# Sharing the attention KV-page loads between the sync queue and the gpsimd queue

A Trainium2 kernel in raw Bass, reviewed for correctness before it was run.

## The reference

~~~python
import functools
import jax, jax.numpy as jnp
from jax import lax
import numpy as np
D_MODEL = 1024
BATCH = 1
SEQ = 256
DEPTH = 1
DEC_BATCH = 8
DEC_SEQ = 8
PAST_LEN = 1024
PAGE_SIZE = 128
ATT_HEADS = 8
ATT_KV_HEADS = 2
HEAD_DIM = 64
ROPE_DIM = HEAD_DIM // 4
ROPE_THETA = 500000.0
IDX_HEADS = 8
IDX_DIM = 64
IDX_ROPE_DIM = IDX_DIM // 4
TOPK_MAX = 256
Q_BLOCK = 128
RET_HEADS = 8
RET_DK = 64
RET_DV = 128
RET_THETA = 10000.0
RET_CHUNK = 128
N_EXPERTS = 32
TOP_K = 4
D_FF = D_MODEL
SWIGLU_LIMIT = 7.0
SWIGLU_ALPHA = 1.702
MOE_BLOCK = 128
NORM_EPS = 1e-6
GN_EPS = 1e-5
ATT_OUT = ATT_HEADS * HEAD_DIM
RET_OUT = RET_HEADS * RET_DV
IN_SPLITS = (ATT_HEADS * HEAD_DIM, ATT_KV_HEADS * HEAD_DIM, ATT_KV_HEADS * HEAD_DIM,
             IDX_HEADS * IDX_DIM, IDX_DIM, IDX_HEADS,
             RET_HEADS * RET_DK, RET_HEADS * RET_DK, RET_OUT, RET_OUT,
             D_MODEL, D_MODEL)
D_IN = sum(IN_SPLITS)
kernel_name = 'hybrid_dsa_retention_moe_step'
def _rmsnorm(x, g):
    xf = x.astype(jnp.float32)
    y = xf * lax.rsqrt(jnp.mean(xf * xf, axis=-1, keepdims=True) + NORM_EPS)
    return (y * g.astype(jnp.float32)).astype(x.dtype)
def _rope(x, pos, rot_dim, theta):
    half = rot_dim // 2
    inv = theta ** (-jnp.arange(half, dtype=jnp.float32) * (2.0 / rot_dim))
    ang = pos.astype(jnp.float32)[:, None] * inv[None, :]
    cos = jnp.cos(ang)[:, None, :]
    sin = jnp.sin(ang)[:, None, :]
    xr = x[..., :rot_dim].astype(jnp.float32)
    x1, x2 = xr[..., :half], xr[..., half:]
    rot = jnp.concatenate([x1 * cos - x2 * sin, x2 * cos + x1 * sin], axis=-1).astype(x.dtype)
    return jnp.concatenate([rot, x[..., rot_dim:]], axis=-1)
def _index_scores(iq, ik, iw):
    dots = jnp.einsum('bthi,bsi->bths', iq, ik, preferred_element_type=jnp.float32) * (IDX_DIM ** -0.5)
    w = iw.astype(jnp.float32) * (IDX_HEADS ** -0.5)
    return jnp.einsum('bths,bth->bts', jax.nn.relu(dots), w)
def _sparse_attend(q, k_sel, v_sel, valid):
    b, t, h, d = q.shape
    qg = q.reshape(b, t, ATT_KV_HEADS, h // ATT_KV_HEADS, d)
    s = jnp.einsum('btjgd,btnjd->btjgn', qg, k_sel, preferred_element_type=jnp.float32) * (HEAD_DIM ** -0.5)
    s = jnp.where(valid[:, :, None, None, :], s, -jnp.inf)
    p = jax.nn.softmax(s, axis=-1).astype(v_sel.dtype)
    o = jnp.einsum('btjgn,btnjd->btjgd', p, v_sel)
    return o.reshape(b, t, h * d)
def _dsa_prompt(q, k, v, iq, ik, iw):
    b, s = q.shape[:2]
    topk = min(TOPK_MAX, s // 4)
    nb = s // Q_BLOCK
    key_pos = jnp.arange(s)
    gather = jax.vmap(lambda a, i: a[i])
    def block(args):
        qb, iqb, iwb, qpos = args
        scores = _index_scores(iqb, ik, iwb)
        causal = key_pos[None, None, :] <= qpos[None, :, None]
        scores = jnp.where(causal, scores, -jnp.inf)
        _, idx = lax.top_k(scores, topk)
        valid = idx <= qpos[None, :, None]
        return _sparse_attend(qb, gather(k, idx), gather(v, idx), valid)
    to_blocks = lambda a: a.reshape(b, nb, Q_BLOCK, *a.shape[2:]).swapaxes(0, 1)
    out = lax.map(block, (to_blocks(q), to_blocks(iq), to_blocks(iw), jnp.arange(s).reshape(nb, Q_BLOCK)))
    return out.swapaxes(0, 1).reshape(b, s, ATT_OUT)
def _dsa_sample(q, k, v, iq, ik, iw, cache_k, cache_v, cache_ik, page_table):
    db, t = q.shape[:2]
    n_pages = PAST_LEN // PAGE_SIZE
    n_keys = PAST_LEN + t
    topk = min(TOPK_MAX, n_keys // 4)
    ik_past = cache_ik[page_table].reshape(db, n_pages * PAGE_SIZE, IDX_DIM)
    ik_all = jnp.concatenate([ik_past, ik.astype(ik_past.dtype)], axis=1)
    scores = _index_scores(iq, ik_all, iw)
    qpos = PAST_LEN + jnp.arange(t)
    causal = jnp.arange(n_keys)[None, None, :] <= qpos[None, :, None]
    scores = jnp.where(causal, scores, -jnp.inf)
    _, idx = lax.top_k(scores, topk)
    valid = idx <= qpos[None, :, None]
    in_past = idx < PAST_LEN
    pidx = jnp.minimum(idx, PAST_LEN - 1)
    phys_page = jnp.take_along_axis(page_table, (pidx // PAGE_SIZE).reshape(db, -1), axis=1).reshape(idx.shape)
    phys_row = phys_page * PAGE_SIZE + pidx % PAGE_SIZE
    nidx = jnp.clip(idx - PAST_LEN, 0, t - 1)
    gather = jax.vmap(lambda a, i: a[i])
    flat_k = cache_k.reshape(-1, ATT_KV_HEADS, HEAD_DIM)
    flat_v = cache_v.reshape(-1, ATT_KV_HEADS, HEAD_DIM)
    sel = in_past[..., None, None]
    k_sel = jnp.where(sel, flat_k[phys_row], gather(k, nidx).astype(flat_k.dtype))
    v_sel = jnp.where(sel, flat_v[phys_row], gather(v, nidx).astype(flat_v.dtype))
    return _sparse_attend(q, k_sel.astype(q.dtype), v_sel.astype(q.dtype), valid)
def _ret_log_gamma():
    return jnp.log(1.0 - 2.0 ** (-5.0 - jnp.arange(RET_HEADS, dtype=jnp.float32)))
def _retention_chunk(state, q, k, v, log_gamma):
    c = q.shape[1]
    i = jnp.arange(c, dtype=jnp.float32)
    diff = i[:, None] - i[None, :]
    decay = jnp.where(diff >= 0, jnp.exp(jnp.maximum(diff, 0.0)[None] * log_gamma[:, None, None]), 0.0)
    qf = q.astype(jnp.float32)
    kf = k.astype(jnp.float32) * (RET_DK ** -0.5)
    vf = v.astype(jnp.float32)
    scores = jnp.einsum('bihd,bjhd->bhij', qf, kf) * decay[None]
    o = jnp.einsum('bhij,bjhv->bihv', scores, vf)
    q_decay = jnp.exp((i + 1.0)[:, None] * log_gamma[None, :])
    o = o + jnp.einsum('bihd,bhdv->bihv', qf * q_decay[None, :, :, None], state)
    k_decay = jnp.exp((c - 1.0 - i)[:, None] * log_gamma[None, :])
    new_state = (state * jnp.exp(c * log_gamma)[None, :, None, None]
                 + jnp.einsum('bjhd,bjhv->bhdv', kf * k_decay[None, :, :, None], vf))
    return new_state, o
def _retention_prompt(q, k, v):
    b, s = q.shape[:2]
    nc = s // RET_CHUNK
    lg = _ret_log_gamma()
    to_chunks = lambda a: a.reshape(b, nc, RET_CHUNK, *a.shape[2:]).swapaxes(0, 1)
    s0 = jnp.zeros((b, RET_HEADS, RET_DK, RET_DV), jnp.float32)
    s_final, o = lax.scan(lambda st, xs: _retention_chunk(st, xs[0], xs[1], xs[2], lg), s0,
                          (to_chunks(q), to_chunks(k), to_chunks(v)))
    return o.swapaxes(0, 1).reshape(b, s, RET_HEADS, RET_DV), s_final
def _retention_sample(q, k, v, state):
    new_state, o = _retention_chunk(state.astype(jnp.float32), q, k, v, _ret_log_gamma())
    return o, new_state
def _head_groupnorm(o):
    mu = jnp.mean(o, axis=-1, keepdims=True)
    var = jnp.mean(jnp.square(o - mu), axis=-1, keepdims=True)
    return (o - mu) * lax.rsqrt(var + GN_EPS)
def _moe(h, w_router, b_router, w_gate_up, b_gate_up, w_down, b_down):
    lead = h.shape[:-1]
    x = h.reshape(-1, D_MODEL)
    n_tok = x.shape[0]
    logits = jnp.einsum('td,de->te', x, w_router, preferred_element_type=jnp.float32) + b_router.astype(jnp.float32)
    top_val, top_idx = lax.top_k(logits, TOP_K)
    gates = jax.nn.softmax(top_val, axis=-1)
    n_asg = n_tok * TOP_K
    e_f = top_idx.reshape(-1)
    tok_f = jnp.arange(n_asg, dtype=jnp.int32) // TOP_K
    w_f = gates.reshape(-1)
    order = jnp.argsort(e_f)
    e_s, tok_s, w_s = e_f[order], tok_f[order], w_f[order]
    counts = jnp.bincount(e_f, length=N_EXPERTS)
    padded = (counts + MOE_BLOCK - 1) // MOE_BLOCK * MOE_BLOCK
    start = jnp.cumsum(counts) - counts
    pend = jnp.cumsum(padded)
    pstart = pend - padded
    dest = pstart[e_s] + jnp.arange(n_asg) - start[e_s]
    n_blocks = -(-n_asg // MOE_BLOCK) + N_EXPERTS
    n_rows = n_blocks * MOE_BLOCK
    row_tok = jnp.zeros((n_rows,), jnp.int32).at[dest].set(tok_s)
    row_w = jnp.zeros((n_rows,), jnp.float32).at[dest].set(w_s)
    blk_expert = jnp.minimum(jnp.searchsorted(pend, jnp.arange(n_blocks) * MOE_BLOCK, side='right'), N_EXPERTS - 1)
    def expert_block(args):
        toks, e = args
        gu = x[toks] @ w_gate_up[e] + b_gate_up[e]
        g = jnp.minimum(gu[:, :D_FF], SWIGLU_LIMIT)
        u = jnp.clip(gu[:, D_FF:], -SWIGLU_LIMIT, SWIGLU_LIMIT)
        act = (u + 1.0) * (g * jax.nn.sigmoid(SWIGLU_ALPHA * g))
        return act @ w_down[e] + b_down[e]
    out = lax.map(expert_block, (row_tok.reshape(n_blocks, MOE_BLOCK), blk_expert))
    out = out.reshape(n_rows, D_MODEL).astype(jnp.float32) * row_w[:, None]
    y = jax.ops.segment_sum(out, row_tok, num_segments=n_tok)
    return y.astype(h.dtype).reshape(*lead, D_MODEL)
def _layer(x, c, pos, attend, retain, g_mix, g_ffn, w_ada, b_ada, w_in, w_pa, w_pb, w_o,
           w_router, b_router, w_gate_up, b_gate_up, w_down, b_down):
    b, s, _ = x.shape
    mod = (jnp.einsum('bd,de->be', jax.nn.silu(c), w_ada) + b_ada)[:, None, :]
    sh1, sc1, gt1, sh2, sc2, gt2 = jnp.split(mod, 6, axis=-1)
    h = _rmsnorm(x, g_mix) * (1.0 + sc1) + sh1
    z = jnp.einsum('bsd,de->bse', h, w_in)
    q, k, v, iq, ik, iw, rq, rk, rv, rg, ga, gb = jnp.split(z, np.cumsum(IN_SPLITS)[:-1].tolist(), axis=-1)
    q = _rope(q.reshape(b, s, ATT_HEADS, HEAD_DIM), pos, ROPE_DIM, ROPE_THETA)
    k = _rope(k.reshape(b, s, ATT_KV_HEADS, HEAD_DIM), pos, ROPE_DIM, ROPE_THETA)
    v = v.reshape(b, s, ATT_KV_HEADS, HEAD_DIM)
    iq = _rope(iq.reshape(b, s, IDX_HEADS, IDX_DIM), pos, IDX_ROPE_DIM, ROPE_THETA)
    ik = _rope(ik.reshape(b, s, 1, IDX_DIM), pos, IDX_ROPE_DIM, ROPE_THETA)[:, :, 0]
    rq = _rope(rq.reshape(b, s, RET_HEADS, RET_DK), pos, RET_DK, RET_THETA)
    rk = _rope(rk.reshape(b, s, RET_HEADS, RET_DK), pos, RET_DK, RET_THETA)
    rv = rv.reshape(b, s, RET_HEADS, RET_DV)
    a_out = attend(q, k, v, iq, ik, iw)
    r_out, r_state = retain(rq, rk, rv)
    r_out = _head_groupnorm(r_out).reshape(b, s, RET_OUT).astype(x.dtype) * jax.nn.silu(rg)
    merged = jax.nn.sigmoid(ga) * (a_out @ w_pa) + jax.nn.sigmoid(gb) * (r_out @ w_pb)
    x = x + gt1 * (merged @ w_o)
    h2 = _rmsnorm(x, g_ffn) * (1.0 + sc2) + sh2
    x = x + gt2 * _moe(h2, w_router, b_router, w_gate_up, b_gate_up, w_down, b_down)
    return x, (k, v, ik, r_state)
def setup_inputs(seed: int = 0) -> dict:
    key = jax.random.key(seed)
    ks = jax.random.split(key, 26)
    f32 = jnp.float32
    nrm = lambda kk, shape, scale: scale * jax.random.normal(kk, shape, f32)
    n_pages = PAST_LEN // PAGE_SIZE
    n_used = DEC_BATCH * n_pages
    n_pool = n_used + max(1, n_used // 4)
    page_table = jax.random.permutation(ks[7], n_pool)[:n_used].reshape(DEC_BATCH, n_pages).astype(jnp.int32)
    return {
        'x_prompt': nrm(ks[0], (BATCH, SEQ, D_MODEL), 1.0),
        'x_sample': nrm(ks[1], (DEC_BATCH, DEC_SEQ, D_MODEL), 1.0),
        'cache_k': nrm(ks[2], (DEPTH, n_pool, PAGE_SIZE, ATT_KV_HEADS, HEAD_DIM), 1.0),
        'cache_v': nrm(ks[3], (DEPTH, n_pool, PAGE_SIZE, ATT_KV_HEADS, HEAD_DIM), 1.0),
        'cache_ik': nrm(ks[4], (DEPTH, n_pool, PAGE_SIZE, IDX_DIM), 1.0),
        'state_ret': nrm(ks[5], (DEPTH, DEC_BATCH, RET_HEADS, RET_DK, RET_DV), 0.3),
        'page_table': page_table,
        'c_prompt': nrm(ks[6], (BATCH, D_MODEL), 1.0),
        'c_sample': nrm(ks[8], (DEC_BATCH, D_MODEL), 1.0),
        'norm_mix_g': 1.0 + nrm(ks[9], (DEPTH, D_MODEL), 0.01),
        'norm_ffn_g': 1.0 + nrm(ks[10], (DEPTH, D_MODEL), 0.01),
        'norm_final_g': 1.0 + nrm(ks[11], (D_MODEL,), 0.01),
        'w_ada': nrm(ks[12], (DEPTH, D_MODEL, 6 * D_MODEL), 0.5 * D_MODEL ** -0.5),
        'b_ada': nrm(ks[13], (DEPTH, 6 * D_MODEL), 0.01),
        'w_in': nrm(ks[14], (DEPTH, D_MODEL, D_IN), D_MODEL ** -0.5),
        'w_branch_a': nrm(ks[15], (DEPTH, ATT_OUT, D_MODEL), ATT_OUT ** -0.5),
        'w_branch_b': nrm(ks[16], (DEPTH, RET_OUT, D_MODEL), RET_OUT ** -0.5),
        'w_out': nrm(ks[17], (DEPTH, D_MODEL, D_MODEL), D_MODEL ** -0.5),
        'w_router': nrm(ks[18], (DEPTH, D_MODEL, N_EXPERTS), D_MODEL ** -0.5),
        'b_router': nrm(ks[19], (DEPTH, N_EXPERTS), 0.01),
        'w_gate_up': nrm(ks[20], (DEPTH, N_EXPERTS, D_MODEL, 2 * D_FF), D_MODEL ** -0.5),
        'b_gate_up': nrm(ks[21], (DEPTH, N_EXPERTS, 2 * D_FF), 0.01),
        'w_down': nrm(ks[22], (DEPTH, N_EXPERTS, D_FF, D_MODEL), D_FF ** -0.5),
        'b_down': nrm(ks[23], (DEPTH, N_EXPERTS, D_MODEL), 0.01),
    }
def reference(x_prompt, x_sample, cache_k, cache_v, cache_ik, state_ret, page_table, c_prompt, c_sample,
              norm_mix_g, norm_ffn_g, norm_final_g, w_ada, b_ada, w_in, w_branch_a, w_branch_b, w_out,
              w_router, b_router, w_gate_up, b_gate_up, w_down, b_down):
    pos_p = jnp.arange(x_prompt.shape[1])
    pos_s = PAST_LEN + jnp.arange(x_sample.shape[1])
    hp, hs = x_prompt, x_sample
    k_p, v_p, ik_p, r_p = [], [], [], []
    k_s, v_s, ik_s, r_s = [], [], [], []
    for l in range(DEPTH):
        lw = (norm_mix_g[l], norm_ffn_g[l], w_ada[l], b_ada[l], w_in[l], w_branch_a[l], w_branch_b[l], w_out[l],
              w_router[l], b_router[l], w_gate_up[l], b_gate_up[l], w_down[l], b_down[l])
        hp, (kk, vv, ii, rr) = _layer(hp, c_prompt, pos_p, _dsa_prompt, _retention_prompt, *lw)
        k_p.append(kk); v_p.append(vv); ik_p.append(ii); r_p.append(rr)
        attend_s = functools.partial(_dsa_sample, cache_k=cache_k[l], cache_v=cache_v[l],
                                     cache_ik=cache_ik[l], page_table=page_table)
        retain_s = functools.partial(_retention_sample, state=state_ret[l])
        hs, (kk, vv, ii, rr) = _layer(hs, c_sample, pos_s, attend_s, retain_s, *lw)
        k_s.append(kk); v_s.append(vv); ik_s.append(ii); r_s.append(rr)
    y_prompt = _rmsnorm(hp, norm_final_g)
    y_sample = _rmsnorm(hs, norm_final_g)
    return (y_prompt, y_sample, jnp.stack(k_p), jnp.stack(v_p), jnp.stack(ik_p), jnp.stack(r_p),
            jnp.stack(k_s), jnp.stack(v_s), jnp.stack(ik_s), jnp.stack(r_s))
_drawn_inputs = setup_inputs
def setup_inputs(seed=0):
    import zlib
    import numpy as np
    out = dict(_drawn_inputs(seed))
    spreads = {}
    factors = {'norm_mix_g': 3.977,
     'norm_ffn_g': 3.512,
     'norm_final_g': 32.015,
     'b_router': 4.116,
     'b_gate_up': 8.0,
     'b_down': 59.28}
    for name, (base, spread) in spreads.items():
        noise = np.random.default_rng([zlib.crc32(name.encode()), seed]).standard_normal(out[name].shape)
        drawn = base * np.exp(spread * noise) if base else spread * noise
        out[name] = __import__('jax').numpy.asarray(drawn.astype(out[name].dtype))
    for name, factor in factors.items():
        out[name] = (out[name] * factor).astype(out[name].dtype)
    return out
~~~

## The kernel before

This version passed the check below.

Parts that the change does not touch are left out, as marked.

~~~python
from contextlib import ExitStack
import numpy as np
import concourse.bass as bass
from concourse import mybir
F32 = mybir.dt.float32
BF16 = mybir.dt.bfloat16
I32 = mybir.dt.int32
U32 = mybir.dt.uint32
ALU = mybir.AluOpType
ACT = mybir.ActivationFunctionType
AX = mybir.AxisListType
P = 128
D = 1024
KT = D // P
SEQ = 256
DB, DS = 8, 8
NS = DB * DS
NPOOL = 80
PAST, PAGE = 1024, 128
NPAGES = PAST // PAGE
PAIRS = DB // 2
KEYS = PAST + DS
NE, TOPK, DFF = 32, 4, 1024
TOK = (P, P, NS)
NTOK = SEQ + NS
BANK = 512
EPS, GN_EPS = 1e-6, 1e-5
ATT_SCALE = 64 ** -0.5
NEG = -1.0e30
TAKEN = -3.0e38
CQ, CK, CV, CIQ, CIK, CIW, CRQ, CRK, CRV, CRG, CGA, CGB, DIN = (
    0, 512, 640, 768, 1280, 1344, 1352, 1864, 2376, 3400, 4424, 5448, 6472)
NZT = 13
LASTW = DIN - 12 * BANK
CAP = 64
XBLK = (NTOK * TOPK) // (CAP + 1)
NBLK = NE + XBLK
PIECES = ((0, 0), (2, 0), (0, 1), (1, 0), (1, 1))
def lg():
    return np.log(1.0 - 2.0 ** (-5.0 - np.arange(8, dtype=np.float64)))
def constants():
# ... lines 42 to 55 left out
    t["selp"] = np.tile(((r % 32 == 0) | (r == 9))[:, None], (1, P))
# ... lines 57 to 62 left out
    t["qdecs"] = np.tile(np.exp((np.arange(DS) + 1.0)[None, :] * lg()[:, None]).reshape(1, -1), (P, 1))
# ... lines 64 to 66 left out
    t["gchunk"] = gc
    bm = np.zeros((P, DB))
    bm[:NS] = np.arange(NS)[:, None] // DS == np.arange(DB)
    t["bm"] = bm
    dm = np.zeros((P, DS))
# ... lines 72 to 85 left out
    t["iota"] = np.tile(np.arange(CAP)[None, :], (P, 1))
# ... lines 87 to 95 left out
CONST_AT, CONST = constants()
# ... lines 97 to 110 left out
def kern(nc, a):
    with ExitStack() as ctx:
        def sb(name, words, dt=F32):
            return ctx.enter_context(nc.sbuf_tensor(name, [P, words], dt))
        def sem(name):
            return ctx.enter_context(nc.semaphore(name))
# ... lines 117 to 124 left out
        rep_b = sb("rep_b", 512, BF16)
        pt = sb("pt", DB * NPAGES, I32)
        ps = ctx.enter_context(nc.psum_tensor("ps", [P, 8 * BANK], F32))
        def const(name):
# ... lines 129 to 154 left out
        iwx, iwcol = scr(4236, 64), scr(4300, 8)
        vnew = scr(4308, 1024).rearrange("p (b n) -> p b n", b=DB)
        ikn = [scr(5332 + 1024 * s, 1024).rearrange("p (n j d) -> p n j d", n=NPAGES, j=2) for s in range(2)]
        ikT = [scr(7380 + KEYS * s, KEYS) for s in range(2)]
        rel_s = scr(9444, KEYS)
        rel_p = [scr(12288, 1024).rearrange("p (h n) -> p h n", h=8), scr(13312, 2048).rearrange("p (h n) -> p h n", h=8)]
        aT3 = aT[:, :].rearrange("p (c n) -> p c n", c=4)
        kvn = [scr(at, 2048).rearrange("p (n d) -> p n d", n=NPAGES) for at in (5332, 9444, 12288, 14336)]
        kT = [scr(7380 + KEYS * s, KEYS) for s in range(2)]
        p_s = scr(0, KEYS)
# ... lines 165 to 211 left out
        S = actT[:, 2304:2496].rearrange("p (t n) -> p t n", t=3)
# ... lines 213 to 223 left out
        ss_done, var_done, rstd_done = sem("ss_done"), sem("var_done"), sem("rstd_done")
        dve_step = sem("dve_step")
        h_done, hT_ready, hT_done = sem("h_done"), sem("hT_ready"), sem("hT_done")
        z_done = sem("z_done")
        o_sem, sa_tr, so_done = sem("o_sem"), sem("sa_tr"), sem("so_done")
        pt_here = sem("pt_here")
        ik_here = [sem("ik_here0"), sem("ik_here1")]
        ikd_done, qk_roped = sem("ikd_done"), sem("qk_roped")
        tr_done, tr_act, tr_dve = sem("tr_done"), sem("tr_act"), sem("tr_dve")
        iwx_done, iw_mm, iw_done = sem("iwx_done"), sem("iw_mm"), sem("iw_done")
        pdot_done, prel_done, psc_done, pcap_done = sem("pdot_done"), sem("prel_done"), sem("psc_done"), sem("pcap_done")
        ikt_tr, ikt_done, sdot_done, srel_done, ssel_done = (
            sem("ikt_tr"), sem("ikt_done"), sem("sdot_done"), sem("srel_done"), sem("ssel_done"))
        ssc_done, pmask_raw, masks_done = sem("ssc_done"), sem("pmask_raw"), sem("masks_done")
        rep_done = sem("rep_done")
        kv_here = [sem(f"kv_here{i}") for i in range(4)]
        vnew_here = sem("vnew_here")
        rot_done, pool_step = sem("rot_done"), sem("pool_step")
        psc2_done, pmx_done, pexp_done, pp_done = sem("psc2_done"), sem("pmx_done"), sem("pexp_done"), sem("pp_done")
        ppt_tr, ppt_done, ppv_done, pa_done = sem("ppt_tr"), sem("ppt_done"), sem("ppv_done"), sem("pa_done")
        kt_tr, kt_done, ssc2_done, smx_done, sexp_done = (
            sem("kt_tr"), sem("kt_done"), sem("ssc2_done"), sem("smx_done"), sem("sexp_done"))
        spt_tr, spt_done, spv_done, sa_done = sem("spt_tr"), sem("spt_done"), sem("spv_done"), sem("sa_done")
        partb_done, gates_done = sem("partb_done"), sem("gates_done")
        ya_mm, ya_done, yb_done = sem("ya_mm"), sem("ya_done"), sem("yb_done")
        kvo, dec_here, st_here, b2_here = sem("kvo"), sem("dec_here"), sem("st_here"), sem("b2_here")
        r_tr, r_ops, r_kT, r_sc, r_sT, r_o, r_gn = (sem(n) for n in ("r_tr", "r_ops", "r_kT", "r_sc", "r_sT", "r_o", "r_gn"))
        rkd_done, r_st, r_s1, gn_var, km_done, ns_mm, ns_done, st_scaled, retp_done = (sem(n) for n in (
            "rkd_done", "r_st", "r_s1", "gn_var", "km_done", "ns_mm", "ns_done", "st_scaled", "retp_done"))
        rows_tr, rows_done, tb_mm, tb_out = sem("rows_tr"), sem("rows_done"), sem("tb_mm"), sem("tb_out")
        gb_sig, x1_done, ss2_done = sem("gb_sig"), sem("x1_done"), sem("ss2_done")
        gf_here, rw_here, h2_done = sem("gf_here"), sem("rw_here"), sem("h2_done")
        lg_mm, m0_done, ex_done, selm_done, pos_mm, gate_done = (sem(n) for n in (
            "lg_mm", "m0_done", "ex_done", "selm_done", "pos_mm", "gate_done"))
        gT_tr, gT_done, ainit_mm, g2_mm, g2_done, late_here, bias_here, flag_done = (sem(n) for n in (
            "gT_tr", "gT_done", "ainit_mm", "g2_mm", "g2_done", "late_here", "bias_here", "flag_done"))
        chunk_here = [sem(f"chunk_here{k}") for k in range(12)]
        chunk_used = sem("chunk_used")
        s_done, sg_done, ebuf_done, x_mm, xg_done, xt_tr, xt_done = (sem(n) for n in (
            "s_done", "sg_done", "ebuf_done", "x_mm", "xg_done", "xt_tr", "xt_done"))
        sgt_tr, sgt_done, g_done, u_done, sig_done, act_done, at_tr, at_done, y_done, cmb_mm, acc_done = (sem(n) for n in (
            "sgt_tr", "sgt_done", "g_done", "u_done", "sig_done", "act_done", "at_tr", "at_done", "y_done", "cmb_mm", "acc_done"))
        ssf_done, yf_done, mul_done, fin_step = sem("ssf_done"), sem("yf_done"), sem("mul_done"), sem("fin_step")
        w_ada = a["w_ada"].rearrange("(k p) n -> p k n", p=P)
        w_in = a["w_in"].rearrange("(k p) n -> p k n", p=P)
        block = ctx.enter_context(nc.Block())
        @block.sync
        def _(sp):
            for i in range(4):
                if i >= 2:
                    sp.wait_ge(tile_done, i - 1)
                sp.dma_start(wt[i % 2], w_ada[:, :, i * BANK:(i + 1) * BANK]).then_inc(w_here[i % 2], 16)
            def load_z_tiles(first, last):
                with sp.Fori(first, last) as it:
                    for s in range(2):
                        sp.wait_ge(tile_done, it * 2 + (3 + s))
                        sp.dma_start(wt[s], w_in[:, :, bass.ds(it * 1024 + s * BANK, BANK)]).then_inc(w_here[s], 16)
            def load_index_keys(b):
                if b == 0:
                    sp.wait_ge(pt_here, 16)
                if b >= 2:
                    sp.wait_ge(ikt_tr, 2 * (b - 1))
                for n in range(NPAGES):
                    page = sp.value_load(pt[0:1, b * NPAGES + n:b * NPAGES + n + 1], min_val=0, max_val=NPOOL - 1)
                    src = a["cache_ik"][bass.ds(page, 1)].rearrange("a s d -> (a s) d")
                    sp.dma_start(ikn[b % 2][:, n, :, :], src.unsqueeze(1).broadcast_to([P, 2, 64])).then_inc(
                        ik_here[b % 2], 16)
            load_z_tiles(0, 1)
            sp.wait_ge(hT_ready, 6)
            load_index_keys(0)
            load_index_keys(1)
            load_z_tiles(1, 4)
            for b in range(2, DB):
                load_index_keys(b)
            load_z_tiles(4, 6)
            sp.wait_ge(tile_done, 15)
            sp.dma_start(wt[0][:, :, 0:LASTW], w_in[:, :, 12 * BANK:DIN]).then_inc(w_here[0], 16)
            def load_tile(n, src, dst=None):
                sp.wait_ge(tile_done, n - 1)
                sp.dma_start(wt[n % 2] if dst is None else dst, src).then_inc(w_here[n % 2], 16)
            def load_attention_keys(b):
                if b == 0:
                    sp.wait_ge(ikt_tr, 2 * DB)
                if b == 1:
                    sp.wait_ge(ssel_done, PAIRS)
                if b == 2:
                    sp.wait_ge(ppv_done, 2)
                if b >= 4:
                    sp.wait_ge(spv_done, (b - 4) // 2 + 1)
                for n in range(NPAGES):
                    page = sp.value_load(pt[0:1, b * NPAGES + n:b * NPAGES + n + 1], min_val=0, max_val=NPOOL - 1)
                    sp.dma_start(kvn[b % 4][:, n, :], a["cache_kv"][bass.ds(page, 1)].rearrange("a s d -> (a s) d")).then_inc(
                        kv_here[b % 4], 16)
            for b in range(DB):
                sp.dma_start(vnew[0:DS, b, :], z3[b * DS:(b + 1) * DS, 2, CV:CIQ]).then_inc(vnew_here, 16)
            load_attention_keys(0)
            load_attention_keys(1)
            for b in range(DB):
                load_tile(17 + b, w_ada[:, :, (4 + b) * BANK:(5 + b) * BANK])
                if b == 1:
                    load_attention_keys(2)
                    load_attention_keys(3)
                if b >= 2 and b + 2 < DB:
                    load_attention_keys(b + 2)
            outs = 0
            for dst, c0, c1 in (("k", CK, CV), ("v", CV, CIQ), ("ik", CIK, CIW)):
                sp.dma_start(a[dst + "_prompt"].rearrange("(t p) n -> p t n", p=P), z3[:, 0:2, c0:c1]).then_inc(kvo, 16)
                sp.dma_start(a[dst + "_sample"], z3[0:NS, 2, c0:c1]).then_inc(kvo, 16)
            sp.wait_ge(kvo, 96)
            sp.wait_ge(ssc2_done, PAIRS)
            sp.dma_start(dec_a, a["dec_p"][:, 0:768]).then_inc(dec_here, 16)
            sp.dma_start(dec_b, a["dec_p"][:, 768:1024]).then_inc(dec_here, 16)
            sp.dma_start(qdec_p, a["qdec_p"]).then_inc(dec_here, 16)
            sp.dma_start(dec_s, a["dec_s"]).then_inc(dec_here, 16)
            sp.wait_ge(partb_done, DB)
            for i in range(8):
                sp.dma_start(partB[i][9:10, :], a["b_ada"][:, (4 + i) * BANK:(5 + i) * BANK]).then_inc(b2_here, 16)
            wta = ring[:, 4096:8192].rearrange("p (c n) -> p c n", c=4)
            load_tile(25, a["w_branch_a"].rearrange("(c p) n -> p c n", p=P), wta)
            sp.wait_ge(spv_done, PAIRS)
            for b in range(DB):
                sp.dma_start(state[64 * (b % 2):64 * (b % 2) + 64, b // 2, :, :],
                             a["state"][b].rearrange("h d v -> d h v")).then_inc(st_here, 16)
            w_b = a["w_branch_b"].rearrange("(k p) n -> p k n", p=P)
            w_o = a["w_out"].rearrange("(k p) n -> p k n", p=P)
            load_tile(26, w_b[:, :, 0:BANK])
            sp.dma_start(wr, a["w_router"].rearrange("(k p) e -> p k e", p=P)).then_inc(rw_here, 16)
            load_tile(27, w_b[:, :, BANK:D])
            sp.dma_start(br, a["b_router"].partition_broadcast(P)).then_inc(rw_here, 16)
            sp.dma_start(gffn, a["norm_ffn_g"].partition_broadcast(P)).then_inc(gf_here, 16)
            sp.wait_ge(retp_done, 1)
            sp.dma_start(a["ret_prompt"].rearrange("(c j) d v -> (j d) c v", j=2), s1).then_inc(kvo, 16)
            for b in range(DB):
                sp.wait_ge(ns_done, b // 2 + 1)
                sp.dma_start(a["ret_sample"][b].rearrange("h d v -> d h v"),
                             state[64 * (b % 2):64 * (b % 2) + 64, b // 2, :, :]).then_inc(kvo, 16)
            load_tile(28, w_o[:, :, 0:BANK])
            load_tile(29, w_o[:, :, BANK:D])
            sp.wait_ge(kvo, 16 * (7 + DB))
            def chunk(e, k):
                if k < 8:
                    return sp.dma_start(ring3[k], a["w_gate_up"][bass.ds(e, 1), k * P:(k + 1) * P, :].rearrange(
                        "a p n -> (a p) n")).then_inc(chunk_here[k], 16)
                r = (k - 8) * 256
                return sp.dma_start(ring3[k].rearrange("p (i n) -> p i n", i=2),
                                    a["w_down"][bass.ds(e, 1), r:r + 256, :].rearrange(
                                        "a (i p) n -> p (a i) n", p=P)).then_inc(chunk_here[k], 16)
            for k in range(8):
                chunk(0, k)
# ... lines 373 to 387 left out
            sp.wait_ge(flag_done, 1)
            more = sp.value_load(pt[0:1, 0:1], min_val=0, max_val=XBLK)
            with sp.If(more > 0):
                sp.wait_ge(flag_done, 2)
                with sp.Fori(0, XBLK) as i:
                    e = sp.value_load(pt[0:1, bass.ds(i + 8, 1)], min_val=0, max_val=NE - 1)
                    for k in range(12):
                        sp.wait_ge(chunk_used, i * 12 + (12 * NE + k - 11))
                        chunk(e, k)
            for t in range(3):
                sp.wait_ge(yf_done, t + 1)
                dst = a["y_prompt"][t * P:(t + 1) * P, :] if t < 2 else a["y_sample"]
                sp.dma_start(dst, x3[0:TOK[t], t, :]).then_inc(o_sem, 16)
            sp.wait_ge(o_sem, 48)
        @block.gpsimd
        def _(pool):
            nc.gpsimd.memset(st[:, :], 1.0).then_inc(zeroed, 1)
            pool.wait_ge(g_here, 32)
            for b in range(DB):
                nc.gpsimd.tensor_scalar(rep_b[0:NS, b * NS:(b + 1) * NS], const("rept")[0:NS], const("bm")[0:NS, b:b + 1],
                                        None, ALU.mult).then_inc(rep_done, 1)
            for t in range(2):
                w = (t + 1) * P
                pool.wait_ge(psc_done, t + 1)
                nc.gpsimd.affine_select(out=sc_p[:, t, 0:w], in_=sc_p[:, t, 0:w], compare_op=ALU.is_ge, fill=NEG,
                                        base=t * P, pattern=[[-1, w]], channel_multiplier=1).then_inc(pcap_done, 1)
            pool.wait_ge(z_done, 5)
            pool.wait_ge(psc_done, 2)
            n_pool = 0
            for t in range(3):
                v = z3[:, t, CRQ:CRV].rearrange("p (h d) -> p h d", d=64)
                x1, x2 = v[:, :, 0:32], v[:, :, 32:64]
                cos, sin = (const(n).rearrange("p (t n) -> p t n", t=3)[:, t, :].unsqueeze(1).broadcast_to([P, 16, 32])
                            for n in ("cosr", "sinr"))
                for dst, x, w in ((rot[0], x1, cos), (rot[1], x2, sin), (rot[2], x2, cos), (rot[3], x1, sin)):
                    nc.gpsimd.tensor_tensor(dst, x, w, ALU.mult).then_inc(pool_step, 1)
                n_pool += 4
                pool.wait_ge(pool_step, n_pool)
                nc.gpsimd.tensor_tensor(x1, rot[0], rot[1], ALU.subtract).then_inc(pool_step, 1)
                nc.gpsimd.tensor_tensor(x2, rot[2], rot[3], ALU.add).then_inc(rot_done, 1)
                n_pool += 1
                pool.wait_ge(rot_done, t + 1)
            for t in range(2):
                w = (t + 1) * P
                pool.wait_ge(pmask_raw, t + 1)
                nc.gpsimd.affine_select(out=mask_p[:, t, 0:w], in_=mask_p[:, t, 0:w], compare_op=ALU.is_ge, fill=NEG,
                                        base=t * P, pattern=[[-1, w]], channel_multiplier=1).then_inc(pcap_done, 1)
            pool.wait_ge(spv_done, PAIRS)
            for t in range(3):
                n = TOK[t]
                if t:
                    pool.wait_ge(r_st, t)
                kd = const("kdec").rearrange("p (t h) -> p t h", t=3)[0:n, t, :].unsqueeze(2).broadcast_to([n, 8, 64])
                nc.gpsimd.tensor_tensor(rkd[0:n], z3[0:n, t, CRK:CRV].rearrange("p (h d) -> p h d", d=64), kd,
                                        ALU.mult).then_inc(rkd_done, 1)
            pool.wait_ge(rkd_done, 3)
            for e in range(4):
                if e >= 2:
                    pool.wait_ge(ns_mm, e - 1)
                for b in range(2):
                    last = nc.gpsimd.tensor_scalar(km[e % 2][0:NS, :, b, :], rkd[0:NS], const("bm")[0:NS, 2 * e + b:2 * e + b + 1],
                                                   None, ALU.mult)
                last.then_inc(km_done, 1)
                if e == 1:
                    pool.wait_ge(r_o, 3)
                    g8 = const("qdecs").rearrange("p (h t) -> p h t", h=8)[:, :, 7].unsqueeze(2).broadcast_to([P, 8, P])
                    for q in range(4):
                        nc.gpsimd.tensor_tensor(state[:, q], state[:, q], g8, ALU.mult).then_inc(st_scaled, 1)
        @block.scalar
        def _(act):
            act.dma_start(cT[:, :], a["cT"]).then_inc(c_here, 16)
            act.dma_start(cst[:, :], a["const"]).then_inc(g_here, 16)
            act.dma_start(pt[0:1, :], a["page_table"]).then_inc(pt_here, 16)
            for t in range(2):
                act.dma_start(x3[:, t, :], a["x_prompt"][0, t * P:(t + 1) * P, :]).then_inc(x_here, 16)
            act.dma_start(x3[0:NS, 2, :], a["x_sample"].rearrange("b t d -> (b t) d")).then_inc(x_here, 16)
            act.dma_start(gmix, a["norm_mix_g"].partition_broadcast(P)).then_inc(g_here, 16)
            act.wait_ge(c_here, 16)
            nc.scalar.activation(junk[:, 0:256], cT[:, :], ACT.Sigmoid).then_inc(ct_sig, 1)
            act.wait_ge(x_here, 48)
            act.wait_ge(ct_done, 1)
            act.wait_ge(zeroed, 1)
            for t in range(3):
                n = TOK[t]
                nc.scalar.activation(junk[0:n, :], x3[0:n, t, :], ACT.Square,
                                     accum_out=st[0:n, t:t + 1]).then_inc(ss_done, 1)
                act.wait_ge(ss_done, t + 1)
            act.wait_ge(part_done, 4)
            act.dma_start(partA[9:10, :], a["b_ada"][:, 0:2048]).then_inc(b_here, 16)
            act.wait_ge(var_done, 1)
            nc.scalar.activation(st[:, 3:6], st[:, 0:3], ACT.Sqrt).then_inc(rstd_done, 1)
            for t in range(3):
                n = TOK[t]
# ... lines 481 to 495 left out
            def evac_tiles(first, last):
                with act.Fori(first, last) as it:
                    for s in range(2):
                        act.wait_ge(tile_done, it * 2 + (5 + s))
                        evac(lambda o, n: bass.ds(it * 1024 + (s * BANK + o), n), 3 * s, BANK)
            evac_tiles(0, 3)
            for i, (n, dst, b, w) in enumerate(((1, ikTn, 2, NTOK), (2, z3[:, 0, CIQ:CIK], 0, 512), (3, z3[:, 1, CIQ:CIK], 1, 512),
# ... lines 503 to 509 left out
            nc.scalar.activation(rel_p[1], bank(4, 4).rearrange("p (h n) -> p h n", h=8), ACT.Relu).then_inc(prel_done, 1)
            for b in range(DB):
                if b >= 2:
                    act.wait_ge(sdot_done, b // 2)
                nc.scalar.activation(ikT[b % 2][:, PAST:KEYS], ikTn[:, SEQ + b * DS:SEQ + (b + 1) * DS], ACT.Copy)
                for i in range(2):
                    act.wait_ge(ikt_tr, 2 * b + i + 1)
                    nc.scalar.activation(ikT[b % 2][:, i * BANK:(i + 1) * BANK], bank(6 + i), ACT.Copy).then_inc(ikt_done, 1)
            act.wait_ge(ssel_done, PAIRS)
            nc.scalar.activation(sc_s[0:NS], ps[0:NS, 0:KEYS], ACT.Copy).then_inc(ssc_done, 1)
            evac_tiles(3, 6)
# ... lines 521 to 536 left out
            for t in range(2):
# ... lines 538 to 546 left out
                if t:
                    act.wait_ge(ppv_done, 1)
                nc.scalar.activation(pT_p[:, 0:t + 1, :, :], bank(b0, 2 * (t + 1)).rearrange("p (s h n) -> p s h n", h=8, n=P),
                                     ACT.Copy).then_inc(ppt_done, 1)
                act.wait_ge(ppv_done, t + 1)
                b0 = (6, 4)[t]
                v = bank(b0, 2).rearrange("p (c j n) -> p c j n", c=4, j=2)
# ... lines 554 to 557 left out
            def sample_rows_out(i):
# ... lines 559 to 562 left out
                nc.scalar.activation(o[64:P], v[64:P, 1], ACT.Copy).then_inc(sa_done, 1)
            for i in range(PAIRS):
                act.wait_ge(smx_done, i + 1)
                if i:
# ... lines 567 to 569 left out
                nc.scalar.activation(p_s, ps[:, 0:KEYS], ACT.Exp, bias=nm[:, 0:1], scale=ATT_SCALE,
                                     accum_out=rs[:, i % 2:i % 2 + 1]).then_inc(sexp_done, 1)
                if i + 1 < PAIRS:
                    keys_out(2 * i + 2)
                    keys_out(2 * i + 3)
                if i:
                    sample_rows_out(i - 1)
            sample_rows_out(PAIRS - 1)
            for t in range(3):
                n = TOK[t]
                nc.scalar.activation(z3[0:n, t, CGB:DIN], z3[0:n, t, CGB:DIN], ACT.Sigmoid).then_inc(gb_sig, 1)
            for t in range(3):
# ... lines 582 to 584 left out
                else:
                    act.wait_ge(spv_done, PAIRS)
                act.wait_ge(r_tr, 2 * t + 2)
                nc.scalar.activation(rkT[:, :, 0:n], bank(1)[:, 0:4 * n].rearrange("p (c n) -> p c n", c=4),
# ... lines 589 to 658 left out
            act.wait_ge(flag_done, 1)
            more = act.value_load(pt[0:1, 0:1], min_val=0, max_val=XBLK)
            with act.If(more > 0):
                experts(XBLK, NE)
# ... lines 663 to 670 left out
        def _(pe):
# ... lines 672 to 749 left out
            for h in range(2):
                last = nc.tensor.matmul(bank(3)[NS * h:NS * h + NS, 0:PAIRS], iwx[0:NS],
                                        const("bm")[0:NS].rearrange("p (i h) -> p h i", h=2)[:, h, :], start=True, stop=True)
            last.then_inc(iw_mm, 1)
            def index_transpose(b):
                pe.wait_ge(ik_here[b % 2], 16 * NPAGES * (b // 2 + 1))
                for i in range(2):
                    if b:
# ... lines 758 to 760 left out
                    for n in range(4):
                        last = nc.tensor.transpose(bank(6 + i)[:, n * P:(n + 1) * P],
                                                   ikn[b % 2][:, 4 * i + n, :, :].rearrange("p j d -> p (j d)"), ident)
                    last.then_inc(ikt_tr, 1)
            iq_s = z3[:, 2, CIQ:CIK]
            index_transpose(0)
            index_transpose(1)
            pe.wait_ge(iw_done, 1)
            for i in range(PAIRS):
                pe.wait_ge(ikt_done, 4 * i + 4)
                if i:
# ... lines 772 to 777 left out
                last.then_inc(sdot_done, 1)
                if i + 1 < PAIRS:
                    index_transpose(2 * i + 2)
                    index_transpose(2 * i + 3)
                pe.wait_ge(srel_done, i + 1)
                for k, w in ((0, BANK), (1, BANK), (2, DS)):
                    last = nc.tensor.matmul(bank(k)[0:NS, 0:w], const("selw")[:, 56 - 2 * DS * i:56 - 2 * DS * i + NS],
                                            rel_s[:, k * BANK:k * BANK + w], start=i == 0, stop=i == PAIRS - 1)
                last.then_inc(ssel_done, 1)
            pe.wait_ge(ssc_done, 1)
            project_tiles(3, 6)
# ... lines 789 to 797 left out
            def prompt_values(t, b0, b1):
# ... lines 799 to 805 left out
                for c in range(4):
                    for s in range(t + 1):
                        last = nc.tensor.matmul(ps[:, b1 * BANK + c * 256:b1 * BANK + (c + 1) * 256],
                                                z3[:, s, CV:CIQ], pT_p[:, s, 2 * c:2 * c + 2, :], start=s == 0, stop=s == t)
                last.then_inc(ppv_done, 1)
            pe.wait_ge(tr_dve, 4)
            pe.wait_ge(ikt_done, 2 * DB)
            prompt_scores(0, 6)
            pe.wait_ge(z_done, NZT)
# ... lines 815 to 817 left out
            def key_transpose(b):
                pe.wait_ge(kv_here[b % 4], 16 * NPAGES * (b // 4 + 1))
                for i in range(2):
                    if b:
# ... lines 822 to 824 left out
                    for n in range(4):
                        last = nc.tensor.transpose(bank(6 + i)[:, n * P:(n + 1) * P], kvn[b % 4][:, 4 * i + n, 0:P], ident)
                    last.then_inc(kt_tr, 1)
            key_transpose(0)
            key_transpose(1)
            pe.wait_ge(masks_done, 1)
            pe.wait_ge(rep_done, DB)
            pe.wait_ge(ppt_done, 2)
            pe.wait_ge(pa_done, 2)
            pe.wait_ge(vnew_here, 16 * DB)
            def sample_rows(i):
                pe.wait_ge(so_done, i + 1)
                nc.tensor.transpose(bank(5)[:, P:2 * P], o_s, ident).then_inc(sa_tr, 1)
            for i in range(PAIRS):
                pe.wait_ge(kt_done, 4 * i + 4)
                if i:
# ... lines 841 to 850 left out
                last.then_inc(ssc2_done, 1)
                if i + 1 < PAIRS:
                    key_transpose(2 * i + 2)
                    key_transpose(2 * i + 3)
# ... lines 855 to 867 left out
                pe.wait_ge(partb_done, 2 * i + 2)
                for n in range(NPAGES):
                    nc.tensor.transpose(bank(3 + n // 4)[:, (n % 4) * P:(n % 4 + 1) * P], p_s[:, n * P:(n + 1) * P], ident)
                nc.tensor.transpose(bank(2)[0:DS, P:2 * P], p_s[:, PAST:KEYS], ident).then_inc(spt_tr, 1)
# ... lines 872 to 874 left out
                for h in range(2):
                    pe.wait_ge(kv_here[(2 * i + h) % 4], 16 * NPAGES * ((2 * i + h) // 4 + 1))
                for n in range(NPAGES + 1):
                    for h in range(2):
                        b = 2 * i + h
                        kk = P if n < NPAGES else DS
                        v = kvn[b % 4][:, n, P:2 * P] if n < NPAGES else vnew[0:DS, b, :]
                        last = nc.tensor.matmul(bank(5)[NS * h:NS * h + NS, 0:P], pT_s[0:kk, n, NS * h:NS * h + NS], v,
                                                start=n == 0, stop=n == NPAGES)
                last.then_inc(spv_done, 1)
            sample_rows(PAIRS - 1)
            pe.wait_ge(sa_done, PAIRS)
            pe.wait_ge(w_here[1], 16 * 13)
            wt_a = ring[:, 4096:8192].rearrange("p (c n) -> p c n", c=4)
# ... lines 889 to 891 left out
            for t in range(3):
# ... lines 893 to 919 left out
                if t == 2:
                    pe.wait_ge(st_here, 16 * DB)
                pe.wait_ge(r_sT, t + 1)
                for c in range(4):
# ... lines 924 to 1106 left out
            experts(NE, 0)
            more = pe.value_load(pt[0:1, 0:1], min_val=0, max_val=XBLK)
            with pe.If(more > 0):
                experts(XBLK, NE)
        @block.vector
        def _(dve):
# ... lines 1113 to 1182 left out
            for n, col, b in ((4, CIQ, 3), (7, CQ, 6)):
                dve.wait_ge(tr_done, n)
                bd = z3[:, 2, col:col + 512]
                step(nc.vector.memset(bd, 0.0))
                bd = bd.rearrange("p (b j c t) -> p j b c t", b=DB, j=2, c=4)
                src = bank(b)[:, 0:256].rearrange("p (c b t) -> p b c t", c=4, b=DB)
                nc.vector.tensor_copy(bd[0:64, 0], src[0:64])
                nc.vector.tensor_copy(bd[64:P, 1], src[64:P]).then_inc(tr_dve, 1)
# ... lines 1191 to 1193 left out
            dve.wait_ge(iw_mm, 1)
            nc.vector.tensor_copy(iwcol[:, 0:PAIRS], bank(3)[:, 0:PAIRS]).then_inc(iw_done, 1)
            dve.wait_ge(iw_done, 1)
            def prompt_index(t):
# ... lines 1198 to 1207 left out
                ins.then_inc(psc_done, 1)
            for i in range(PAIRS):
                dve.wait_ge(sdot_done, i + 1)
                if i:
                    dve.wait_ge(ssel_done, i)
                nc.vector.tensor_scalar(rel_s, ps[:, 3 * BANK:3 * BANK + KEYS], 0.0, iwcol[:, i:i + 1],
                                        ALU.max, ALU.mult).then_inc(srel_done, 1)
# ... lines 1215 to 1234 left out
            for t in range(2):
# ... lines 1236 to 1247 left out
                nc.vector.tensor_tensor(p_p[:, :, 0:w], p_p[:, :, 0:w], rs.unsqueeze(2).broadcast_to([P, 8, w]),
                                        ALU.mult).then_inc(pp_done, 1)
            for i in range(PAIRS):
                dve.wait_ge(ssc2_done, i + 1)
                step(nc.vector.tensor_reduce(mx[:, 0:1], ps[:, 0:KEYS], AX.X, ALU.max))
# ... lines 1253 to 1258 left out
                if i:
                    dve.wait_ge(spv_done, i)
                nc.vector.tensor_copy(pT_s[:, 0:NPAGES, :], bank(3, 2).rearrange("p (n q) -> p n q", q=P))
                nc.vector.tensor_copy(pT_s[0:DS, NPAGES, :], bank(2)[0:DS, P:2 * P]).then_inc(spt_done, 1)
                step(nc.vector.reciprocal(rs[:, i % 2:i % 2 + 1], rs[:, i % 2:i % 2 + 1]))
                dve.wait_ge(spv_done, i + 1)
                if i:
                    dve.wait_ge(sa_tr, i)
# ... lines 1267 to 1429 left out
            while w < NE:
# ... lines 1431 to 1433 left out
                w *= 2
            nc.vector.tensor_copy(pt[0:1, 0:1], run[0:1, NE - 1:NE]).then_inc(flag_done, 1)
            def pick(n, tab, i, n_zero):
                if not n_zero:
                    dve.wait_ge(x_mm, n)
                for t in range(3):
                    last = nc.vector.tensor_scalar(S[:, t, :], const("iota"), tab[:, t, bass.ds(i, 1)], None, ALU.is_equal)
                last.then_inc(s_done, 1)
            def pick_gates(n, tab, gates, i):
                dve.wait_ge(at_tr, n + 1)
                for t in range(3):
                    last = nc.vector.tensor_scalar(Sg[:, t, :].rearrange("p (i n) -> p i n", i=2),
                                                   const("iota").unsqueeze(1).broadcast_to([P, 2, CAP]), tab[:, t, bass.ds(i, 1)],
                                                   gates[:, t, bass.ds(i, 1)], ALU.is_equal, ALU.mult)
                last.then_inc(sg_done, 1)
            def pick_bias(n, sel, i, n_zero):
                if not n_zero:
                    dve.wait_ge(chunk_used, n * 12 - 4)
                nc.vector.tensor_copy(ebuf, sel[:, :, bass.ds(i, 1)].broadcast_to([P, 4, CAP])).then_inc(ebuf_done, 1)
            def add_results(n):
                for i, (t, half) in enumerate(PIECES):
# ... lines 1455 to 1493 left out
            dve.wait_ge(flag_done, 1)
            more = dve.value_load(pt[0:1, 0:1], min_val=0, max_val=XBLK)
            with dve.If(more > 0):
                iota_x = const("iota")[:, 0:XBLK].unsqueeze(2).broadcast_to([P, XBLK, NE])
# ... lines 1498 to 1514 left out
                for q in range(4):
                    step(nc.vector.tensor_scalar(sel_x[:, q, :], eidx, const("pcol")[:, q:q + 1], None, ALU.is_equal))
                nc.vector.tensor_copy(pt[0:1, 8:8 + XBLK], eidx[0:1]).then_inc(flag_done, 1)
                experts(XBLK, NE, pos_x, gate_x, sel_x)
            dve.wait_ge(g2_done, 2)
# ... lines 1520 to 1544 left out
def kernel(**inputs):
# ... lines 1546 to 1549 left out
    c = np.zeros((32, D), np.float32)
    c[0], c[1:1 + DB] = v["c_prompt"][0], v["c_sample"]
    w_in = v["w_in"][0]
    wq = w_in[:, CQ:CK].reshape(D, 2, 4, 64).transpose(0, 2, 1, 3).reshape(D, CK)
    arrays = {
        "x_prompt": v["x_prompt"], "x_sample": v["x_sample"], "page_table": v["page_table"].reshape(1, -1),
        "norm_mix_g": v["norm_mix_g"][0], "norm_ffn_g": v["norm_ffn_g"][0], "norm_final_g": v["norm_final_g"],
        "cache_kv": np.concatenate([v[n][0].reshape(NPOOL, PAGE, P) for n in ("cache_k", "cache_v")], axis=2),
        "cache_ik": v["cache_ik"][0], "state": v["state_ret"][0],
        "cT": c.reshape(32, KT, P).transpose(2, 1, 0).reshape(P, KT * 32),
# ... lines 1560 to 1568 left out
    outputs = {"y_prompt": (SEQ, D), "y_sample": (NS, D), "k_prompt": (SEQ, P), "v_prompt": (SEQ, P), "ik_prompt": (SEQ, 64),
               "ret_prompt": (8, 64, P), "k_sample": (NS, P), "v_sample": (NS, P), "ik_sample": (NS, 64),
               "ret_sample": (DB, 8, 64, P)}
    shapes = {"y_prompt": (1, SEQ, D), "y_sample": (DB, DS, D), "k_prompt": (1, 1, SEQ, 2, 64), "v_prompt": (1, 1, SEQ, 2, 64),
              "ik_prompt": (1, 1, SEQ, 64), "ret_prompt": (1, 1, 8, 64, P), "k_sample": (1, DB, DS, 2, 64),
# ... lines 1574 to 1576 left out
    a = {k[3:]: nc.dram_tensor(k, x.shape, mybir.dt.from_np(x.dtype), kind="ExternalInput").ap()
         for k, x in arrays.items()}
    for k, s in outputs.items():
        a[k] = nc.dram_tensor(k, s, F32, kind="ExternalOutput").ap()
# ... lines 1581 to 1584 left out
~~~

## The change

The paged key and value loads for the eight sample sequences were all issued from the sync engine, between its adaLN weight tiles. The change lifts `load_attention_keys` out of the sync block and passes it the issuing engine. Sync loads the even sequences and gpsimd the odd ones, so the two sequences of a pair are fetched side by side and each engine computes half of the page addresses. Buffers, semaphores and per-sequence guards stay the same.

~~~diff
--- before.py
+++ after.py
@@ -265,8 +265,21 @@
             "sgt_tr", "sgt_done", "g_done", "u_done", "sig_done", "act_done", "at_tr", "at_done", "y_done", "cmb_mm", "acc_done"))
         ssf_done, yf_done, mul_done, fin_step = sem("ssf_done"), sem("yf_done"), sem("mul_done"), sem("fin_step")
         w_ada = a["w_ada"].rearrange("(k p) n -> p k n", p=P)
         w_in = a["w_in"].rearrange("(k p) n -> p k n", p=P)
+        def load_attention_keys(q, b):
+            if b == 0:
+                q.wait_ge(ikt_tr, 2 * DB)
+            if b == 1:
+                q.wait_ge(ssel_done, PAIRS)
+            if b == 2:
+                q.wait_ge(ppv_done, 2)
+            if b >= 4:
+                q.wait_ge(spv_done, (b - 4) // 2 + 1)
+            for n in range(NPAGES):
+                page = q.value_load(pt[0:1, b * NPAGES + n:b * NPAGES + n + 1], min_val=0, max_val=NPOOL - 1)
+                q.dma_start(kvn[b % 4][:, n, :], a["cache_kv"][bass.ds(page, 1)].rearrange("a s d -> (a s) d")).then_inc(
+                    kv_here[b % 4], 16)
         block = ctx.enter_context(nc.Block())
         @block.sync
         def _(sp):
             for i in range(4):
@@ -300,32 +313,15 @@
             sp.dma_start(wt[0][:, :, 0:LASTW], w_in[:, :, 12 * BANK:DIN]).then_inc(w_here[0], 16)
             def load_tile(n, src, dst=None):
                 sp.wait_ge(tile_done, n - 1)
                 sp.dma_start(wt[n % 2] if dst is None else dst, src).then_inc(w_here[n % 2], 16)
-            def load_attention_keys(b):
-                if b == 0:
-                    sp.wait_ge(ikt_tr, 2 * DB)
-                if b == 1:
-                    sp.wait_ge(ssel_done, PAIRS)
-                if b == 2:
-                    sp.wait_ge(ppv_done, 2)
-                if b >= 4:
-                    sp.wait_ge(spv_done, (b - 4) // 2 + 1)
-                for n in range(NPAGES):
-                    page = sp.value_load(pt[0:1, b * NPAGES + n:b * NPAGES + n + 1], min_val=0, max_val=NPOOL - 1)
-                    sp.dma_start(kvn[b % 4][:, n, :], a["cache_kv"][bass.ds(page, 1)].rearrange("a s d -> (a s) d")).then_inc(
-                        kv_here[b % 4], 16)
             for b in range(DB):
                 sp.dma_start(vnew[0:DS, b, :], z3[b * DS:(b + 1) * DS, 2, CV:CIQ]).then_inc(vnew_here, 16)
-            load_attention_keys(0)
-            load_attention_keys(1)
+            load_attention_keys(sp, 0)
             for b in range(DB):
                 load_tile(17 + b, w_ada[:, :, (4 + b) * BANK:(5 + b) * BANK])
-                if b == 1:
-                    load_attention_keys(2)
-                    load_attention_keys(3)
-                if b >= 2 and b + 2 < DB:
-                    load_attention_keys(b + 2)
+                if b % 2 == 1 and b + 1 < DB:
+                    load_attention_keys(sp, b + 1)
             outs = 0
             for dst, c0, c1 in (("k", CK, CV), ("v", CV, CIQ), ("ik", CIK, CIW)):
                 sp.dma_start(a[dst + "_prompt"].rearrange("(t p) n -> p t n", p=P), z3[:, 0:2, c0:c1]).then_inc(kvo, 16)
                 sp.dma_start(a[dst + "_sample"], z3[0:NS, 2, c0:c1]).then_inc(kvo, 16)
@@ -431,8 +427,11 @@
                 w = (t + 1) * P
                 pool.wait_ge(pmask_raw, t + 1)
                 nc.gpsimd.affine_select(out=mask_p[:, t, 0:w], in_=mask_p[:, t, 0:w], compare_op=ALU.is_ge, fill=NEG,
                                         base=t * P, pattern=[[-1, w]], channel_multiplier=1).then_inc(pcap_done, 1)
+            pool.wait_ge(pt_here, 16)
+            for b in range(1, DB, 2):
+                load_attention_keys(pool, b)
             pool.wait_ge(spv_done, PAIRS)
             for t in range(3):
                 n = TOK[t]
                 if t:
~~~

## The check

The check is the build for the chip, then a run in the instruction-level simulator with its race detector on. The run must end, and the outputs must be finite and agree with the reference within bounds. The ways it can end:

A. it passes
B. a data race: two accesses to the same memory (SBUF, PSUM or DRAM) that nothing orders, a PSUM bank conflict among them
C. a semaphore race: a wait that different increments can meet, or an increment or clear that is not ordered with a wait and can change what the wait sees
D. deadlock or hang: instructions wait on each other for ever, whether the build finds the cycle, the simulator stops, or the run times out
E. NaN or inf turns up in an output or on the way
F. wrong values: finite, but they differ from the reference by more than the check allows
G. a read of memory that was never written or still holds another tile's data, or an access out of bounds
H. the build refuses the kernel: no space, an operand or instruction that the hardware rules do not allow, or a check of the builder such as low-precision accumulation
I. the chip stops the program with an error

## The review, before the run

**Semaphore counts: safe.** Sequence b uses `kv_here[b % 4]`. Indices 0 and 2 are now raised only by sync, and 1 and 3 only by gpsimd. Each load adds 8 × 16 = 128. PE waits for `16 * NPAGES * (b // 4 + 1)`, which is 128 and then 256. The second round (b = 4..7) is held by `spv_done`, which PE raises after it has passed the 128 waits, so no wait can be met by the wrong round.

**Deadlock: none found.**
- Sync issues keys 2 after tile 18, keys 4 after tile 20 and keys 6 after tile 22.
- `load_tile(20)` waits for `tile_done` 19, meaning tiles 0..18, which are finished by pair 0. `key_transpose(4)` is in pair 1.
- `load_tile(22)` waits for `tile_done` 21, finished by pair 1. `key_transpose(6)` is in pair 2.
- gpsimd waits for `spv_done` 1 and 2 before keys 5 and 7. Its later work starts at `spv_done, PAIRS` anyway, and its mask work is issued before the new loop.

**Page table: safe.** gpsimd gets its own `pool.wait_ge(pt_here, 16)`. DVE's later writes to `pt` follow the attention that consumed these loads.

**Build: likely fine.** These are plain row copies without cast or transpose, so a DMA from gpsimd is legal. The register-addressed source has the same form as on sync.

**Reuse of the four KV buffers, per sequence.**
- b = 0, sync: `ikt_tr, 2 * DB` protects `ikn` at 5332. Unchanged.
- b = 1, gpsimd: `ssel_done, PAIRS` protects `rel_s` at 9444. The guard moves with the load, so this is safe.
- b = 2, sync: `ppv_done, 2`. Unchanged.
- b = 5 and 7, gpsimd: `spv_done` 1 and 2 release `kvn[1]` and `kvn[3]`. Safe.
- b = 3, gpsimd: **there is no guard.** The helper tests `b == 0`, `b == 1`, `b == 2` and `b >= 4`. Before the change, sync ran 2 and then 3, so the `ppv_done, 2` wait for b = 2 also covered b = 3. Now sync performs that wait and gpsimd issues the load.

**What gpsimd has observed when it loads b = 3.** It has `psc_done` 2, `pmask_raw` 2, its own rotation semaphores and `ssel_done` 4. All of these come before prompt attention finishes. PE raises the last `ssel_done`, then runs `project_tiles(3, 6)`, and only later `prompt_scores` and `prompt_values`. The eight DMAs can therefore start before or during prompt softmax.

**What lies there.** `kvn[3]` is `scr(14336, 2048)`, words 14336..16383. `rel_p[1]` covers 13312..15359, but `psc_done` 2 closes that overlap.

The other tenants are in omitted lines. `p_p` is 8 × 256 = 2048 words and `pT_p` is 2 × 8 × 128 = 2048 words. Together they fill 12288..16383 exactly, which is `kvn[2]` plus `kvn[3]`. The old wait on `ppv_done`, which counts the last reads of `pT_p`, placed before loads 2 and 3, fits this layout.

The lower scratch offers little room. `vnew`, `kvn[0]` and `kvn[1]` may be loading during prompt attention, and words 0..4235 appear to hold scores and masks.

If either `p_p` or `pT_p` is in the upper half, gpsimd's page DMA writes it with nothing ordering it against ACT's `ppt_done` copy, DVE's normalisation or PE's reads in `prompt_values`. That is both a write-write and a read-write conflict. On a machine the result would be either corrupted prompt attention or overwritten keys for sequence 3. The race detector should report it before any comparison of values.

The place that deserves the least trust is `load_attention_keys(pool, b)` at b = 3. It needs its own `ppv_done, 2` wait, for example `if b in (2, 3)`. The one way to pass is that the hidden layout keeps prompt attention out of words 14336..16383.

Chances: A 9%, B 81%, C 2%, D 2%, E 1%, F 2%, G 1%, H 2%, I 0%.

Forecast: B

## The result

The version failed with a data race.

~~~text
RaceCondition: Single-core race (core 0)
WRITE(ring) without proper synchronization with prior op WRITE(ring) that updates kv_here3 to 16, but this WRITE only waited on kv_here3 >= 0. The prior op is SDMA packets on SWDGE queue 0 (qPoolDynamic) engines 0,1,2,3,4,5,6,7,8,9,10,11,12,13,14,15 (#8 on engine 0).
Prior Instruction I-2008 :  PL DMACopy out=[dt.float32@ring_set+22528:[[24576, 128], [1, 256]], R64[Pool_bcreg0_lo:Pool_bcreg0_hi]] in=[dt.float32@in_cache_kv_set:R[Pool_tmp_2006][[256, 128], [1, 256]], R64[Pool_bcreg0_lo:Pool_bcreg0_hi]] queue=qPoolDynamic mode=Copy oob_is_err=True cce_op=AluOpType.bypass single_packet=False ant_dge_precooked=False  update:S[kv_here3]+=16
Current Instruction I-2620 : ACT Activation wait:S[ppt_tr]>=1 out=[dt.float32@ring_set+22528:[[24576, 128], [1, 1024]]] in=[dt.float32@ps_set+2048:[[4096, 128], [1, 1024]], 0, 1, 0] func=ActivationFunctionType.Copy  update:S[ppt_done]++1
~~~

## The repair

A later version passed the same check. Against the failing version:

~~~diff
--- before.py
+++ after.py
@@ -265,19 +265,19 @@
             "sgt_tr", "sgt_done", "g_done", "u_done", "sig_done", "act_done", "at_tr", "at_done", "y_done", "cmb_mm", "acc_done"))
         ssf_done, yf_done, mul_done, fin_step = sem("ssf_done"), sem("yf_done"), sem("mul_done"), sem("fin_step")
         w_ada = a["w_ada"].rearrange("(k p) n -> p k n", p=P)
         w_in = a["w_in"].rearrange("(k p) n -> p k n", p=P)
         def load_attention_keys(q, b):
             if b == 0:
                 q.wait_ge(ikt_tr, 2 * DB)
             if b == 1:
                 q.wait_ge(ssel_done, PAIRS)
-            if b == 2:
+            if b in (2, 3):
                 q.wait_ge(ppv_done, 2)
             if b >= 4:
                 q.wait_ge(spv_done, (b - 4) // 2 + 1)
             for n in range(NPAGES):
                 page = q.value_load(pt[0:1, b * NPAGES + n:b * NPAGES + n + 1], min_val=0, max_val=NPOOL - 1)
                 q.dma_start(kvn[b % 4][:, n, :], a["cache_kv"][bass.ds(page, 1)].rearrange("a s d -> (a s) d")).then_inc(
                     kv_here[b % 4], 16)
         block = ctx.enter_context(nc.Block())
         @block.sync
~~~

## Why

**The fault.** In `load_attention_keys` the reuse guards are keyed on the sequence number: `if b == 0`, `if b == 1`, `if b == 2`, `if b >= 4`. No branch names b = 3.

Before the change, sync called the loads for 2 and then 3. Its `wait_ge(ppv_done, 2)` for b = 2 therefore also held back the DMAs of b = 3 behind it. The change gives the odd sequences to gpsimd through `for b in range(1, DB, 2)` and `load_attention_keys(pool, b)`. Sync still performs the b = 2 wait, but gpsimd never does. A wait on one engine's queue does not by itself hold back another's instructions.

**What lies at that address.**
- The prior op is a gpsimd DMA that raises `kv_here3` to 16, the first increment of that semaphore. `kv_here[3]` serves b = 3 and b = 7, and b = 3 comes first on gpsimd. This is page n = 0 of b = 3, so `kvn[3]` starts at ring word 22528.
- The current op is an ACT copy that waits `ppt_tr` >= 1, reads 1024 words from `ps` word 2048 (bank 4), writes ring word 22528 and raises `ppt_done`. This is the copy into `pT_p` for prompt block t = 0. `pT_p` therefore starts where `kvn[3]` starts.
- For t = 1 the same statement copies `2 * (t + 1)` = 4 banks, which is 2048 words. `kvn[3]` is `scr(14336, 2048)`, also 2048 words, so that copy covers all of it.

**The order of events.** Before b = 3, gpsimd has waited for `g_here` 32, two `psc_done`, `z_done` 5, two `pmask_raw`, its own rotation semaphores, `pt_here`, and `ssel_done` 4 for b = 1. In PE's code the last `ssel_done` comes before `project_tiles(3, 6)` and `prompt_scores`, and so before prompt probabilities exist. None of these waits shows that `pT_p` is finished. The page DMA was issued first. ACT's copy then wrote the same words having waited for nothing on `kv_here3`, which is the message's "only waited on kv_here3 >= 0".

**The repair.** The single line `if b in (2, 3):` makes gpsimd itself wait for `ppv_done` 2 before load 3. PE raises `ppv_done` on the last `prompt_values` matmul of each block. Those matmuls read `pT_p`, and they follow ACT's `ppt_done` copies. The second increment therefore means that both copies and all their reads are over. This is a real ordering and does not merely silence the checker.

It adds no cycle. gpsimd has already issued its two mask `affine_select`s and load 1 when it reaches the wait. PE passes `ppt_done` 2 and `pa_done` 2 before the pair loop that transposes key 3. The repaired version passed.

The other lines of the change stay in the repaired version. They are the rest of the lifted function, its `q` argument, the even-sequence calls on sync, the odd-sequence loop on gpsimd and `pool.wait_ge(pt_here, 16)`.

**Not settled.** The run stopped at the first report, so the values a race would produce are not shown (not run). Where `p_p` lies is in omitted lines. The message places only `pT_p`.

## On a chip

Yes: on a chip nothing orders the gpsimd DMA against ACT's copy or PE's reads, since engines synchronise only through semaphores, as the Trainium skill's architecture page states. If the page lands first, prompt probabilities overwrite sequence 3's keys and values while `kv_here[3]` still reaches 128; if it lands between the copy and PE's reads, prompt attention is wrong. Either way the code raises no error; this rests on that page and the code, and was not run on a chip.

## The review in hindsight

The forecast was right, and so was the cause. The step that decided it was walking the helper's branches one sequence at a time on the engine that now issues each, ending at "b = 3, gpsimd: **there is no guard.**" The next step listed most of what gpsimd had waited for by then, held that all of it comes before prompt attention finishes, and showed this in PE's order for the last `ssel_done`. That made accidental cover by another semaphore unlikely.

The tenant of the buffer was in omitted lines. The review sized `p_p` and `pT_p` at 2048 words each and took the position of the old `ppv_done, 2` wait as evidence that they share `kvn[2]` and `kvn[3]`. The message confirms this for `pT_p` at the start of `kvn[3]`. The suggested fix, `if b in (2, 3)`, is the repair that passed.

## What to carry to other kernels

When work issued in order by one engine is divided between two, list every wait that protected each piece, including waits performed only for an earlier piece in the same queue. A wait holds back later instructions of its own engine, and another engine's only where a further semaphore carries the order across. So check, for every buffer an engine reuses, which wait that engine has performed that carries the order, directly or through such a semaphore. Guards selected by a trip number deserve a table of trip, issuing engine, and the waits that engine has performed.
